# A change to a kernel

A Trainium2 kernel in Tile. Each change is traced through the code before it is run; then its result is given, and at the end why.

## The inputs

From the reference program:

~~~python
D_MODEL = 1024
BATCH = 1
SEQ = 256
DEPTH = 2
N_MIXERS = 2
N_SSM_LAYERS = (DEPTH + 1) // 2
N_ATT_LAYERS = DEPTH // 2
SSM_WIDTH = D_MODEL // 2
SSM_CH = 16
SSM_GROUPS = SSM_WIDTH // SSM_CH
SSM_STATE = 64
DT_MIN, DT_MAX = 1e-3, 1e-1
HEAD_DIM = 64
N_HEADS = D_MODEL // HEAD_DIM
N_KV_HEADS = N_HEADS // 4
KV_GROUP = N_HEADS // N_KV_HEADS
IDX_HEADS = max(4, D_MODEL // 128)
IDX_DIM = 64
TOPK_MAX = 256
Q_BLOCK = 128
ROPE_THETA = 10000.0
ATT_SPLITS = (N_HEADS * HEAD_DIM, N_KV_HEADS * HEAD_DIM, N_KV_HEADS * HEAD_DIM,
              IDX_HEADS * IDX_DIM, IDX_DIM, IDX_HEADS)
ATT_IN_COLS = sum(ATT_SPLITS)
D_FF = 4 * D_MODEL
NORM_EPS = 1e-6
DEPTH_2 = 1
SSD_EXPAND = 2
D_INNER = SSD_EXPAND * D_MODEL
SSD_HEAD_DIM = 64
SSD_HEADS = D_INNER // SSD_HEAD_DIM
SSD_GROUPS = 8
D_STATE = 128
SSD_CONV = 4
SSD_CHUNK = 128
SSD_CONV_DIM = D_INNER + 2 * SSD_GROUPS * D_STATE
SSD_NORM_GROUP = D_INNER // SSD_GROUPS
ATTN_WINDOWS = (128, 512, 2048)
ATTN_BLOCK = 128
def setup_inputs(seed=0):
    out = dict(first_inputs(seed))
    for name, value in second_inputs(seed + 1).items():
        if name != "x":
            out[name + "_2"] = value
    return out
def setup_inputs(seed=0):
    import zlib
    import numpy as np
    out = dict(_drawn_inputs(seed))
    spreads = {}
    factors = {'ssm_lam_re': 49.958,
     'norm1_g_2': 2.832,
     'ssd_conv_b_2': 8.0,
     'd_skip_2': 21.654,
     'ssd_norm_g_2': 4.318,
     'q_norm_g_2': 8.0,
     'k_norm_g_2': 8.0,
     'norm2_g_2': 3.214,
     'ffn_conv_b_2': 8.0}
    for name, (base, spread) in spreads.items():
        noise = np.random.default_rng([zlib.crc32(name.encode()), seed]).standard_normal(out[name].shape)
        drawn = base * np.exp(spread * noise) if base else spread * noise
        out[name] = __import__('jax').numpy.asarray(drawn.astype(out[name].dtype))
    for name, factor in factors.items():
        out[name] = (out[name] * factor).astype(out[name].dtype)
    return out
~~~

## The kernel

This version passes the check below. Parts that the changes do not touch are left out, as marked.

~~~python
import heapq
import math
from contextlib import ExitStack
import numpy as np
import concourse.bass as bass
import concourse.tile as tile
from concourse import mybir
from concourse._compat import with_exitstack
F32 = mybir.dt.float32
F32R = mybir.dt.float32r
I32 = mybir.dt.int32
BF16 = mybir.dt.bfloat16
AF = mybir.ActivationFunctionType
OP = mybir.AluOpType
AX = mybir.AxisListType
PSUM = bass.MemoryType.PSUM
T = 256
DM = 1024
KD = DM // 128
FF = 4096
WU = 1024
MAGIC = 12582912.0
NEG = -1e30
# ... lines 24 to 29 stand in the diff
MORE = 1
FF2 = 2816
NFT2 = FF2 // 128
@with_exitstack
def kernel_body(ctx: ExitStack, tc: tile.TileContext, d: dict, out: bass.AP, stages=None):
    nc = tc.nc
    act, dve, pe, pool = nc.scalar, nc.vector, nc.tensor, nc.gpsimd
    load, small = nc.sync.dma_start, nc.gpsimd.dma_start
    const = ctx.enter_context(tc.tile_pool(name="const", bufs=1))
    act_p = ctx.enter_context(tc.tile_pool(name="acts", bufs=1))
    nrm_p = ctx.enter_context(tc.tile_pool(name="nrm", bufs=2))
    sm_p = ctx.enter_context(tc.tile_pool(name="sm", bufs=4))
    raw_p = ctx.enter_context(tc.tile_pool(name="raw", bufs=4))
    w_p = ctx.enter_context(tc.tile_pool(name="w", bufs=8))
    ps_mm = ctx.enter_context(tc.tile_pool(name="ps_mm", bufs=4, space=PSUM))
    ps_acc = ctx.enter_context(tc.tile_pool(name="ps_acc", bufs=2, space=PSUM))
    ident = const.tile([128, 128], F32, name="ident")
    load(ident, d["c_ident"])
    x = act_p.tile([128, 2, DM], F32, name="x")
    def load_x():
        for h in range(2):
            load(x[:, h, :], d["x"][0, h * 128:(h + 1) * 128, :])
    mhalf = const.tile([128, 8], F32, name="mhalf")
    dve.memset(mhalf, -0.5)
    xTh = act_p.tile([128, 2, KD, 128], F32R, name="xTh")
    xTl = act_p.tile([128, 2, KD, 128], F32R, name="xTl")
    HS = (slice(0, 128), slice(128, 256))
    def mm_tile():
        return ps_mm.tile([128, 512], F32, tag="mm", name="mm")
    def acc_tile():
        return ps_acc.tile([128, 1024], F32, tag="acc", name="acc")
    clock = [0.0, 0]
    pend = []
# ... lines 63 to 69 left out
    def after(delay, fn):
        it = Later(clock[0] + delay, fn)
        clock[1] += 1
        heapq.heappush(pend, (it.due, clock[1], it))
        return it
# ... lines 75 to 78 left out
    def need(*items):
        for it in items:
            while it is not None and not it.done:
                due, _, nx = heapq.heappop(pend)
                clock[0] = max(clock[0], due)
                nx.run()
    def split(hi, lo, src):
        act.copy(hi, src)
# ... lines 87 to 90 left out
    stream = {"plan": [], "at": 0, "units": [], "sent": 0, "got": 0, "done": 0}
# ... lines 92 to 107 left out
        raw = raw_p.tile([128, WU], F32, tag="raw", name="raw")
        hi = wp.tile([128, WU], F32R, tag="wh", name="wh")
# ... lines 110 to 117 left out
    def planned(w, r0, nr, c0, ncol):
        per = WU // ncol
        for k in range(0, nr, per):
            m = min(per, nr - k)
            yield k, m, w[(r0 + k) * 128:(r0 + k + m) * 128, c0:c0 + ncol].rearrange("(k p) n -> p k n", p=128)
    def plan(w, r0, nr, c0, ncol):
        stage = stream["stage"]
        stream["plan"].append((id(w), r0, nr, c0, ncol))
        for k, m, src in planned(w, r0, nr, c0, ncol):
            stream["units"].append([src, None, None, stage, None])
    def block(w, r0, nr, c0, ncol):
        assert stream["plan"][stream["at"]] == (id(w), r0, nr, c0, ncol), (stream["plan"][stream["at"]], r0, nr, c0, ncol)
        stream["at"] += 1
        units = []
        per = WU // ncol
        for k in range(0, nr, per):
            m = min(per, nr - k)
            i = stream["got"]
            stream["got"] += 1
            while stream["sent"] <= i:
                send()
            wh, wl = stream["units"][i][1:3]
            units += [(k + j, wh[:, j, :], wl[:, j, :], j == m - 1) for j in range(m)]
        pump()
        return units
# ... lines 143 to 149 left out
    def tok_mms(dst, aTh, aTl, h, units, k0=0, first=True, last=True, final=None):
        n = units[0][1].shape[1]
        cuts = [(a, min(n, a + 512)) for a in range(0, n, 512)]
        for i, (k, wh, wl, end) in enumerate(units):
            for m, (lhs, rhs) in enumerate(((aTh, wh), (aTh, wl), (aTl, wh))):
                for a, b in cuts:
                    pe.matmul(dst[:, a:b], half(lhs, k0 + k, h), rhs[:, a:b],
                              start=first and i == 0 and m == 0, stop=last and i == len(units) - 1 and m == 2)
            if (h == 1) if final is None else final:
                consumed(end)
            tick(n * 0.00127)
    def feat_mms(dst, aTh, aTl, units, c0, final=False):
        for i, (k, wh, wl, end) in enumerate(units):
            for m, (lhs, rhs) in enumerate(((wh, aTh), (wh, aTl), (wl, aTh))):
                pe.matmul(dst.rearrange("p (h t) -> p h t", h=2), lhs[:, c0:c0 + 128], rhs[:, :, k, :],
# ... lines 165 to 168 left out
    def gain_rows(src):
        g = nrm_p.tile([128, DM], F32, tag="gain", name="gain", bufs=2)
        load(g, src.partition_broadcast(128))
        return g
    HALVES = (slice(0, 512), slice(512, 1024))
    squared = [None]
    def row_rstd(src):
        ss = sm_p.tile([128, 3], F32, tag="ss", name="ss")
        junk = nrm_p.tile([128, 512], BF16, tag="junk", name="junk", bufs=1)
        for i, cs in enumerate(HALVES):
            squared[0] = act.activation(junk, src[:, cs], AF.Square, accum_out=ss[:, i:i + 1])
# ... lines 180 to 184 left out
    def transposes(src, n=4):
        tp = mm_tile()
# ... lines 187 to 190 left out
    def to_T(hi, lo, src, h, nk, plain=None):
        for a in range(0, nk, 4):
            tv = transposes(src[:, a * 128:(a + 4) * 128]).rearrange("p (k t) -> p k t", t=128)
            if plain is not None:
                act.copy(plain[a // 4][:, :, HS[h]], tv)
            else:
                split(hi[:, h, a:a + 4, :], lo[:, h, a:a + 4, :], tv)
    def pre_norm(h, gain, delay, plain=None):
        r = row_rstd(x[:, h, :])
        xs = nrm_p.tile([128, DM], F32, tag="xs", name="xs")
        for cs in HALVES:
            dve.scalar_tensor_tensor(xs[:, cs], x[:, h, cs], r, gain[:, cs], OP.mult, OP.mult)
        xready[h] = after(delay, lambda: to_T(xTh, xTl, xs, h, KD, plain))
    xready = [None, None]
    def post_norm(h, acc, gain):
        r = row_rstd(acc)
        t = nrm_p.tile([128, DM], F32, tag="xs", name="pn_t")
        for cs in HALVES:
            dve.scalar_tensor_tensor(t[:, cs], acc[:, cs], r, gain[:, cs], OP.mult, OP.mult)
            dve.tensor_tensor(x[:, h, cs], x[:, h, cs], t[:, cs], OP.add)
    def add_x(h, acc, scale=None):
        for cs in HALVES:
            if scale is None:
                dve.tensor_tensor(x[:, h, cs], x[:, h, cs], acc[:, cs], OP.add)
            else:
                dve.scalar_tensor_tensor(x[:, h, cs], acc[:, cs], scale, x[:, h, cs], OP.mult, OP.add)
# ... lines 217 to 223 left out
    def mlp_plan(i):
        w1, w2 = W["mlp_w1"][i], W["mlp_w2"][i]
        for c in range(EARLY):
            plan(w1, 0, KD, c * 512, 512)
        for c in range(EARLY, NC):
            plan(w1, 0, KD, c * 512, 512)
            plan(w2, (c - EARLY) * 4, 4, 0, DM)
        plan(w2, (NC - EARLY) * 4, 4 * EARLY, 0, DM)
    def mlp(i, fin, hook):
        w1, w2 = W["mlp_w1"][i], W["mlp_w2"][i]
        acc = [acc_tile() for _ in range(2)]
        with tc.tile_pool(name=f"mlp{i}", bufs=2) as mp:
            def hid_tiles():
                return [mp.tile([128, 2, 4, 128], F32R, tag=t, name=t, bufs=3) for t in ("hh", "hl")]
            hid, hdl = {}, {}
            early = [block(w1, 0, KD, c * 512, 512) for c in range(EARLY)]
            for h in range(2):
                need(xready[h])
                for c in range(EARLY):
                    if h == 0:
                        hid[c] = hid_tiles()
                    ps = mm_tile()
                    tok_mms(ps, xTh, xTl, h, early[c])
                    r = relu2(mp, ps)
                    hdl[c, h] = after(2.0, lambda c=c, h=h, r=r: to_T(hid[c][0], hid[c][1], r, h, 4))
            for c in range(EARLY, NC):
                units = block(w1, 0, KD, c * 512, 512)
                hid[c] = hid_tiles()
                for b in range(0, 4, 2):
                    ps = mm_tile()
                    for e in range(2):
                        feat_mms(ps[:, e * T:(e + 1) * T], xTh, xTl, units, (b + e) * 128, b + e == 3)
# ... lines 256 to 258 left out
                units = block(w2, p * 4, 4, 0, DM)
                for h in range(2):
                    need(hdl.get((p, h)))
                    tok_mms(acc[h], *hid[p], h, units, 0, p == 0, False)
                if c == 4:
                    hook()
            units = block(w2, (NC - EARLY) * 4, 4 * EARLY, 0, DM)
            for h in range(2):
                for j in range(EARLY):
                    tok_mms(acc[h], *hid[NC - EARLY + j], h, [(k - 4 * j, a, b, e) for k, a, b, e in units[4 * j:4 * j + 4]],
                            0, False, j == EARLY - 1)
                fin(h, acc[h])
    def s5(hook):
        w_in, w_glu, w_out = d["ssm_w_in"][0], d["ssm_w_glu"][0], d["ssm_w_out"][0]
# ... lines 273 to 275 left out
        pp = st.enter_context(tc.tile_pool(name="s5", bufs=1, side="right"))
        rst = ExitStack()
        rp = rst.enter_context(tc.tile_pool(name="s5r", bufs=3, side="right"))
# ... lines 279 to 297 left out
        for c, nm in enumerate(("ssm_b_re", "ssm_b_im")):
            small(bnat[:, c], d[nm][0].rearrange("(s e) p c -> (e p) s c", e=2))
        cnat = wslot("wh").rearrange("p (c f e q) -> p c f e q", c=2, f=4, e=2)
        for c, nm in enumerate(("ssm_c_re", "ssm_c_im")):
# ... lines 302 to 305 left out
        for k in range(0, KD, 2):
            t = raw_p.tile([128, WU], F32, tag="raw", name="win")
            load(t.rearrange("p (k n) -> p k n", n=512),
                 w_in[k * 128:(k + 2) * 128, :].rearrange("(k p) n -> p k n", p=128))
# ... lines 310 to 316 left out
        tp = mm_tile()
# ... lines 318 to 325 left out
        need(*xready)
        def project(f):
            ps = mm_tile()
            for k in range(KD):
                pe.matmul(ps[:, :T], win[k][:, f * 128:(f + 1) * 128], xTf[k // 4][:, k % 4, :],
                          start=k == 0, stop=k == KD - 1)
            act.copy(u[:, f], ps[:, :T])
        def turn_C():
            for c in range(2):
                tp = mm_tile()
# ... lines 336 to 410 left out
        for c in range(2):
            tp = mm_tile()
# ... lines 413 to 415 left out
            act.copy(BT[:, c], tp.rearrange("p (f q) -> p f q", q=128))
# ... lines 417 to 420 left out
        def drive(i):
            bu = bus[i] = acc_tile().rearrange("p (e c t) -> p c e t", c=2, e=2)
# ... lines 423 to 461 left out
        def turn_in(i):
            bu, cs, sn = bus.pop(i), cosT[i], sinT[i]
            t1, t2, z1, z2, p3, p4 = prods[i] = [
                rp.tile([128, 2, T], F32, tag=f"r{n}", name=f"r{n}", bufs=2 if n in (2, 3) else 3) for n in range(6)]
            dve.tensor_tensor(t1, bu[:, 0], cs, OP.mult)
            dve.tensor_tensor(t2, bu[:, 1], sn, OP.mult)
            pool.tensor_tensor(t1, t1, t2, OP.add)
            dve.tensor_tensor(p3, bu[:, 1], cs, OP.mult)
            dve.tensor_tensor(p4, bu[:, 0], sn, OP.mult)
            pool.tensor_tensor(p3, p3, p4, OP.subtract)
        def turn_out(i):
            cs, sn = cosT[i], sinT[i]
# ... lines 474 to 478 left out
            dve.tensor_tensor(t1, z1, cs, OP.mult)
            dve.scalar_tensor_tensor(t2, z2, -1.0, sn, OP.mult, OP.mult)
            dve.tensor_tensor(p3, z1, sn, OP.mult)
            dve.tensor_tensor(p4, z2, cs, OP.mult)
            prods[i] = ((0, t1), (0, t2), (1, p3), (1, p4))
        def emit_y(i):
            f4 = i // 2
            if i % 2 == 0:
                yps[f4] = mm_tile()
            for e in range(2):
                s4, qs = rows(i, e)
                for n, (c, pr) in enumerate(prods[i]):
# ... lines 491 to 504 left out
        for i in range(8):
# ... lines 506 to 510 left out
            if i == 7:
                for g in (acc_tile(), acc_tile()):
                    gps += [g[:, cs] for cs in HALVES]
# ... lines 514 to 527 left out
        for h in range(2):
            acc = acc_tile()
            for k in range(4):
                for cs in HALVES:
                    pe.matmul(acc[:, cs], v[k][:, HS[h]], wo[k][:, cs], start=k == 0, stop=k == 3)
            tick(6.9)
            fin(h, acc)
        base_w["cap"] = 8
        st.close()
    def rope(dst, tmp, src, cos, sin, nh):
        cb = cos[:, None, :].to_broadcast([128, nh, 64])
        dve.tensor_tensor(dst, src, cb, OP.mult)
        for a, b in ((0, 32), (32, 0)):
            sb = sin[:, None, a:a + 32].to_broadcast([128, nh, 32])
            dve.tensor_tensor(tmp[:, :, a:a + 32], src[:, :, b:b + 32], sb, OP.mult)
        dve.tensor_tensor(dst, dst, tmp, OP.add)
    def heads(t):
        return t.rearrange("p (n e) -> p n e", e=64)
    def dsa_plan():
        w_in, w_out = W["att_w_in"][0], W["att_w_out"][0]
        for n in range(2):
            plan(w_in, 0, KD, 1536 + 292 * n, 292)
        for c0 in (1024, 0, 512):
            plan(w_in, 0, KD, c0, 512)
        plan(w_out, 0, KD, 0, DM)
    def dsa(hook):
        w_in, w_out = W["att_w_in"][0], W["att_w_out"][0]
        st = ExitStack()
        sp = st.enter_context(tc.tile_pool(name="dsa", bufs=1))
        rp = st.enter_context(tc.tile_pool(name="dsat", bufs=2))
        cosr = sp.tile([128, 2, 64], F32, name="cosr")
        sinr = sp.tile([128, 2, 64], F32, name="sinr")
        base = sp.tile([128, T], F32, name="base")
        load(cosr, d["c_cos"])
        load(sinr, d["c_sin"])
        load(base, d["c_base"])
        pj = sp.tile([128, 2, 584], F32, name="pj")
        wis = sp.tile([128, 2, 8], F32, name="wis")
# ... lines 566 to 569 left out
        kT = sp.tile([128, 4, T], F32, name="kT")
        qT = sp.tile([128, 2, 8, 128], F32, name="qT")
        NK = (128, 256)
        ti, tk, tq, tix = {}, {}, {}, {}
        def idx_T(h, io):
            iof = io.rearrange("p n e -> p (n e)")
            act.copy(qiT[:, h], transposes(iof[:, :512]).rearrange("p (j t) -> p j t", t=128))
            act.copy(kiT[:, HS[h]], transposes(iof[:, 512:640], 1)[:, :128])
            nk = NK[h]
            per = 512 // nk
            sco = rp.tile([128, T], F32, tag="sco", name="sco")[:, :nk]
            def scores(j0):
                need(*[ti[i] for i in range(h)])
                pss = [mm_tile().rearrange("p (j s) -> p j s", s=nk) for _ in range(2)]
                for j in range(j0, j0 + per):
                    for e in range(2):
                        es = slice(e * 64, e * 64 + 64)
                        pe.matmul(pss[e][:, j - j0, :], qiT[es, h, j, :], kiT[es, :nk], start=True, stop=True,
                                  tile_position=(e * 64, 0))
                clock[0] += per * 2 * nk * 0.0017
                rels = []
                for e in range(2):
                    rel = rp.tile([128, per, nk], F32, tag="PT", name="rel")
                    act.activation(rel, pss[e], AF.Relu)
                    rels.append(rel)
                for j in range(j0, j0 + per):
                    for e in range(2):
                        hd = 2 * j + e
                        w = wis[:, h, hd:hd + 1]
                        if hd == 0:
                            dve.tensor_scalar(sco, rels[e][:, j - j0], w, None, OP.mult)
                        else:
                            dve.scalar_tensor_tensor(sco, rels[e][:, j - j0], w, sco, OP.mult, OP.add)
            def topk(j0):
                scores(j0)
                bs = base[:, T - nk:]
                dve.scalar_tensor_tensor(sco, bs, 1e30, sco, OP.add, OP.add)
                m8 = rp.tile([128, 8], F32, tag="m8", name="m8")
                for _ in range(8):
                    dve.max(m8, sco)
                    dve.match_replace(sco, m8, sco, TAKEN)
                dve.tensor_scalar(sco, sco, TAKEN, 1e30, OP.is_equal, OP.mult)
                dve.tensor_tensor(bias[:, h, :nk], sco, bs, OP.add)
            if h == 0:
                tix[h] = after(1.5, lambda: topk(0))
            else:
                def first():
# ... lines 617 to 635 stand in the diff
                ps = mm_tile()
                tok_mms(ps, xTh, xTl, h, units)
                fn(h, ps)
        def on_kv(h, ps):
            act.copy(kv[:, h], ps)
            kr = rp.tile([128, 4, 2, 64], F32, tag="S", name="kr")
            kt = rp.tile([128, 4, 64], F32, tag="rt", name="kt", bufs=1)
            rope(kr[:, :, 0, :], kt, heads(kv[:, h, :256]), cosr[:, h], sinr[:, h], 4)
# ... lines 644 to 649 stand in the diff
                qt = rp.tile([128, 8, 64], F32, tag="rt", name="qt", bufs=1)
                rope(qr, qt, heads(ps), cosr[:, h], sinr[:, h], 8)
                tq[h, n] = after(3.6, lambda: act.copy(
                    qT[:, h, n * 4:n * 4 + 4],
                    transposes(qr.rearrange("p n e -> p (n e)")).rearrange("p (j t) -> p j t", t=128)))
            return fn
        oh, ol = xTh, xTl
        fins = {}
        def att(h, n):
            need(ti[h])
            while not tix[h].done:
                need(tix[h])
            need(tq[h, n // 2], *[tk[i] for i in range(h + 1)])
            nk = NK[h]
            aps = acc_tile().rearrange("p (e j s) -> p e j s", e=2, j=2)
            S = rp.tile([128, 4, T], F32, tag="S", name="S")[:, :, :nk]
            mx = rp.tile([128, 4], F32, tag="mx", name="mx")
            den = rp.tile([128, 4], F32, tag="den", name="den")
            for j in range(2):
                for e in range(2):
                    es = slice(e * 64, e * 64 + 64)
                    pe.matmul(aps[:, e, j, :nk], qT[es, h, 2 * n + j, :], kT[es, n, :nk], start=True, stop=True,
                              tile_position=(e * 64, 0))
            clock[0] += 4 * nk * 0.0017
            for j in range(2):
                for e in range(2):
                    i = 2 * j + e
                    dve.tensor_tensor_reduce(S[:, i], aps[:, e, j, :nk], bias[:, h, :nk], 1.0, -3e38,
                                             OP.add, OP.max, mx[:, i:i + 1])
            dve.tensor_scalar(mx, mx, -0.125, None, OP.mult)
            for i in range(4):
                act.activation(S[:, i], S[:, i], AF.Exp, scale=0.125, bias=mx[:, i:i + 1], accum_out=den[:, i:i + 1])
            dve.reciprocal(den, den)
            for i in range(4):
                dve.tensor_scalar(S[:, i], S[:, i], den[:, i:i + 1], None, OP.mult)
            def turn_P():
                PTs = []
                for s in range(nk // 128):
                    tp = mm_tile()
                    for i in range(4):
                        pe.transpose(tp[:, i * 128:(i + 1) * 128], S[:, i, s * 128:(s + 1) * 128], ident)
                    clock[0] += 0.44
                    PT = rp.tile([128, 2, 2, 128], F32, tag="PT", name="PT")
                    act.copy(PT, tp.rearrange("p (j e t) -> p j e t", j=2, e=2))
                    PTs.append(PT)
                def pv():
                    ops = mm_tile()
                    for s, PT in enumerate(PTs):
                        for e in range(2):
                            pe.matmul(ops[e * 64:e * 64 + 64, :256].rearrange("p (j t) -> p j t", j=2),
                                      kv[:, s, 256 + n * 64:256 + n * 64 + 64], PT[:, :, e, :],
                                      start=s == 0, stop=s == nk // 128 - 1, tile_position=(0, e * 64))
                    clock[0] += 0.5 * len(PTs)
                    split(oh[:, h, 2 * n:2 * n + 2, :], ol[:, h, 2 * n:2 * n + 2, :],
                          ops[:, :256].rearrange("p (j t) -> p j t", j=2))
                fins[h, n] = after(1.1, pv)
            fins[h, n] = after(3.2 + nk * 0.011, turn_P)
        def settle(h):
            for n in range(4):
# ... lines 709 to 715 stand in the diff
        for i, (h, n) in enumerate(((0, 0), (0, 1), (0, 2), (0, 3), (1, 0), (1, 1), (1, 2), (1, 3))):
            starts[h, n] = after((5.0, 9.0, 16.0, 19.0, 22.0, 27.0, 32.0, 37.0)[i], lambda h=h, n=n: att(h, n))
        tok_chunk(512, on_q(1))
        units = block(w_out, 0, KD, 0, DM)
        for h in range(2):
            settle(h)
            acc = acc_tile()
            tok_mms(acc, oh, ol, h, units)
            fin(h, acc)
        st.close()
    ZC, XC, DTC, QC, KC, VC, GSC, GAC = 0, 2048, 6144, 6176, 7712, 9248, 10784, 11808
    DENSE2 = (("z", 0), ("ga", 0), ("z", 1), ("ga", 1), ("z", 2), ("gs", 0), ("z", 3), ("gs", 1))
    COL2 = {"z": ZC, "ga": GAC, "gs": GSC}
    def mix2_plan():
        w_in, wsp, wap, wo = (W[n][0] for n in ("w_in_2", "w_ssd_proj_2", "w_attn_proj_2", "w_out_2"))
        for rd in range(2):
# ... lines 732 to 739 stand in the diff
        for nm, c in DENSE2:
            plan(w_in, 0, KD, COL2[nm] + c * 512, 512)
        for k0 in range(0, 16, 4):
            plan(wsp, k0, 4, 0, DM)
        plan(wo, 0, KD, 0, DM)
    def mix2(hook):
        w_in, wsp, wap, wo = (W[n][0] for n in ("w_in_2", "w_ssd_proj_2", "w_attn_proj_2", "w_out_2"))
        st = ExitStack()
        lp = st.enter_context(tc.tile_pool(name="m2l", bufs=1))
        dtcs = lp.tile([128, 2, 64], F32, name="dtcs")
        csT = lp.tile([32, 2, T], F32R, name="csT")
        dec = lp.tile([128, 32], F32, name="dec")
        cwb = lp.tile([128, 5, 32], F32, name="cwb")
        sng = lp.tile([128, 16], F32, name="sng")
        dsk = lp.tile([128, 16], F32, name="dsk")
        epsc = lp.tile([128, 1], F32, name="epsc")
        dve.memset(epsc, EPS)
        ga = lp.tile([128, 2, DM], F32, name="ga")
        xp = st.enter_context(tc.tile_pool(name="m2x", bufs=34))
        xbc = [xp.tile([128, T], F32, tag="f1k", name="xbc") for _ in range(32)]
        yst = ExitStack()
        yp = yst.enter_context(tc.tile_pool(name="m2y", bufs=1))
        yah = yp.tile([128, 2, 4, 128], F32R, name="yah")
        yal = yp.tile([128, 2, 4, 128], F32R, name="yal")
        def tok_chunk(c0, fn):
            units = block(w_in, 0, KD, c0, 512)
            for h in range(2):
                ps = mm_tile()
                tok_mms(ps, xTh, xTl, h, units)
                fn(h, ps)
        def feat_chunk(c0, fn):
            units = block(w_in, 0, KD, c0, 512)
            for b in range(0, 4, 2):
                ps = mm_tile().rearrange("p (b t) -> p b t", t=T)
                for e in range(2):
                    feat_mms(ps[:, e, :], xTh, xTl, units, (b + e) * 128, b + e == 3)
                fn(b, ps)
        def dt_part():
# ... lines 778 to 788 left out
            units = block(w_in, 0, KD, DTC, 128)
            ps = acc_tile()
            feat_mms(ps[:, :T], xTh, xTl, units, 0, True)
# ... lines 792 to 817 left out
            a, cs = v, m
# ... lines 819 to 821 left out
            for c in range(2):
                dve.tensor_tensor_scan(cs[:, HS[c]], one.to_broadcast([32, 128]), a[:, HS[c]], 0.0, OP.mult, OP.add)
            split(csT[:, 0], csT[:, 1], cs)
            dve.tensor_scalar(dt2[32:64], cs, -1.0, None, OP.mult)
            last = xbc[9][:32, :128]
            act.activation(last, cs[:, 0:128], AF.Exp, scale=-1.0, bias=cs[:, 127:128])
            def turn_dt():
                tp = mm_tile()
# ... lines 830 to 834 left out
            return after(25.0, turn_dt)
        def conv_chunk(c):
            def fn(b, ps):
                for e in range(2):
# ... lines 839 to 844 left out
                    th = cv_p.tile([128, T], F32, tag="th", name="th", bufs=1)
# ... lines 846 to 849 left out
        ap = ast.enter_context(tc.tile_pool(name="m2a", bufs=1))
        at_p = ast.enter_context(tc.tile_pool(name="m2at", bufs=2))
# ... lines 852 to 858 left out
        live = {}
        def attention(rd):
            qT, kT, v, fins = live[rd]
            psum = {}
            def item(h, hp, e):
# ... lines 864 to 866 left out
                sps = acc_tile()
                for g in range(3):
                    pe.matmul(sps[:, g * nh * 128:(g + 1) * nh * 128], qT[es, g * 2 + hp, HS[h]],
                              kT[es, g * 2 + hp, :nh * 128], start=True, stop=True, tile_position=(e * 64, 0))
                clock[0] += nb * 0.2
                P = at_p.tile([128, 768], F32, tag="P2", name="P2")[:, :nb * 128]
# ... lines 873 to 878 left out
                dve.reciprocal(mx[:, 1:2], mx[:, 1:2])
                dve.tensor_scalar(P, P, mx[:, 1:2], None, OP.mult)
                def turn_P():
                    PTs = []
                    for b0 in range(0, nb, 3):
                        tp = transposes(P[:, b0 * 128:(b0 + 3) * 128], 3)
                        PT = at_p.tile([128, 384], F32, tag="PT2", name="PT2")
                        act.copy(PT, tp[:, :384])
                        PTs.append(PT)
                    def pv():
                        if e == 0:
                            psum[h, hp] = mm_tile()
                        ops = psum[h, hp]
                        for b in range(nb):
                            g, s = divmod(b, nh)
                            c0 = (2 * hp + e) * 64
                            pe.matmul(ops[es, :128], v[:, s, g, c0:c0 + 64],
                                      PTs[b // 3][:, (b % 3) * 128:(b % 3 + 1) * 128],
                                      start=b == 0, stop=b == nb - 1, tile_position=(0, e * 64))
                        clock[0] += nb * 0.12
                        if e == 1:
                            split(yah[:, h, rd * 2 + hp, :], yal[:, h, rd * 2 + hp, :], ops[:, :128])
                    fins[h, hp, e] = after(1.0, pv)
                fins[h, hp, e] = after(2.6 + nb * 0.3, turn_P)
            for i in range(8):
                h, hp, e = i // 4, (i // 2) % 2, i % 2
                fins[h, hp, e] = after(1.0 + i * 5.0, lambda h=h, hp=hp, e=e: item(h, hp, e))
        def settle(fins):
            for k in list(fins):
                while not fins[k].done:
                    need(fins[k])
        for rd in range(2):
            qT = ap.tile([128, 6, T], F32, tag="qT2", name="qT2")
# ... lines 912 to 924 stand in the diff
                dst = (qT, kT)[w]
                qs = at_p.tile([128, 8, 64], F32, tag="P2", name="qs")
                ss = at_p.tile([128, 8], F32, tag="qss", name="qss")
                act.activation(qs, pv, AF.Square)
                dve.tensor_reduce(ss, qs, AX.X, OP.add)
                rr = at_p.tile([128, 8], F32, tag="qrr", name="qrr")
                dve.tensor_scalar(ss, ss, 1.0 / 64, EPS, OP.mult, OP.add)
                pool.tensor_tensor(rr, ss, mhalf, OP.pow)
                dve.tensor_tensor(qs, pv, rr[:, :, None].to_broadcast([128, 8, 64]), OP.mult)
                def turn():
                    tp = transposes(qs.rearrange("p n e -> p (n e)"))
# ... lines 936 to 952 stand in the diff
            for c in range(4):
                conv_chunk(4 * (1 - rd) + c)
            if rd == 0:
                need(dtl)
                settle(live[0][3])
        settle(live[1][3])
        ast.close()
        units = block(wap, 0, 4, 0, DM)
        for h in range(2):
            acc = acc_tile()
            tok_mms(acc, yah, yal, h, units)
            act.copy(ga[:, h], acc)
        yst.close()
        hook()
        gp = st.enter_context(tc.tile_pool(name="m2g", bufs=1))
        gs = gp.tile([128, 2, DM], F32, name="gs")
        yh, yl = {}, {}
        sst = ExitStack()
        sp = sst.enter_context(tc.tile_pool(name="m2s", bufs=1))
        stp = sst.enter_context(tc.tile_pool(name="m2st", bufs=1))
        sel = sp.tile([32, 32], F32R, name="sel")
        act.copy(sel, ident[:32, :32])
        late = sp.tile([128, T], F32, name="late")
        load(late, d["c_late"])
        lateb = sp.tile([128, T], BF16, name="lateb")
        dve.tensor_copy(lateb, late)
        identb = sp.tile([128, 128], BF16, name="identb")
        dve.tensor_copy(identb, ident)
        ones = sp.tile([128, 1], F32, name="ones")
        dve.memset(ones, 1.0)
        zs, gl = {}, {}
        def group(g):
            BT, CT = xbc[16 + g], xbc[24 + g]
            R = acc_tile().rearrange("p (h c l) -> p h c l", h=4, c=2)
            RE = mm_tile().rearrange("p (h l) -> p h l", h=4)
# ... lines 988 to 999 left out
            tp = mm_tile()
# ... lines 1001 to 1003 left out
            cb = mm_tile()
# ... lines 1005 to 1013 left out
            act.copy(Bt, cb[:, 256:384])
# ... lines 1015 to 1017 left out
            for c in range(2):
# ... lines 1019 to 1022 left out
                Ms.append(M)
            def state():
                pps = mm_tile()
                pe.matmul(pps[:, :256], Bt, Xd.rearrange("p h q -> p (h q)"), start=True, stop=True)
                clock[0] += 0.45
                act.copy(prev, heads(pps[:, :256]))
                gl[g] = after(LAG_OUT, outputs)
            def outputs():
                if g not in zs:
                    gl[g] = after(1.0, outputs)
                    return
                yps = mm_tile().rearrange("p (f c l) -> p f c l", f=2, c=2)
# ... lines 1035 to 1053 left out
                gl[g] = after(LAG_SQ, lambda: sums(y, sq))
            def sums(y, sq):
                ps = mm_tile()
# ... lines 1057 to 1063 left out
                gl[g] = after(LAG_RS, lambda: norm(y, rs, ps))
# ... lines 1065 to 1074 left out
            gl[g] = after(LAG_ST, state)
        def gate(nm, c):
            def fn(h, ps):
                cs = HALVES[c]
                if nm == "gs":
                    act.activation(gs[:, h, cs], ps, AF.Tanh, scale=0.5)
                else:
                    t = stp.tile([128, 512], F32, tag="gt", name="gt")
                    act.activation(t, ps, AF.Tanh, scale=0.5)
                    dve.scalar_tensor_tensor(ga[:, h, cs], t, 1.0, ga[:, h, cs], OP.add, OP.mult)
            tok_chunk(COL2[nm] + c * 512, fn)
        def z_chunk(c):
            z = stp.tile([128, 4, T], F32, tag="z2", name="z2", bufs=2)
# ... lines 1088 to 1092 left out
        def wait_group(g):
            while not gl[g].done:
                need(gl[g])
        for g, (nm, c) in enumerate(DENSE2):
            if g:
                wait_group(g - 1)
            gl[g] = after(LAG_IN, lambda g=g: group(g))
# ... lines 1100 to 1103 left out
        need(gl[7])
        acc = [acc_tile() for _ in range(2)]
        merged = {}
        for k0 in range(0, 16, 4):
            units = block(wsp, k0, 4, 0, DM)
# ... lines 1109 to 1111 left out
            for h in range(2):
                tok_mms(acc[h], yh, yl, h, units, k0, k0 == 0, k0 == 12)
                if k0 == 12:
                    for cs in HALVES:
                        dve.scalar_tensor_tensor(gs[:, h, cs], gs[:, h, cs], 1.0, acc[h][:, cs], OP.add, OP.mult)
                        dve.tensor_tensor(gs[:, h, cs], gs[:, h, cs], ga[:, h, cs], OP.add)
                    merged[h] = after(3.0, lambda h=h: to_T(xTh, xTl, gs[:, h], h, KD))
        units = block(wo, 0, KD, 0, DM)
        for h in range(2):
            need(merged[h])
            acc = acc_tile()
            tok_mms(acc, xTh, xTl, h, units)
            fin(h, acc)
        st.close()
    NI = NFT2 // 2
    def ffn2_plan():
        wu, wd = W["w_up_2"][0], W["w_down_2"][0]
        for i in range(NI):
            for hf in range(2):
                plan(wu, 0, KD, hf * FF2 + i * 256, 256)
            if i >= EARLY:
                plan(wd, 2 * (i - EARLY), 2, 0, DM)
        plan(wd, 2 * (NI - EARLY), 2 * EARLY, 0, DM)
    def ffn2(hook):
        wu, wd = W["w_up_2"][0], W["w_down_2"][0]
        st = ExitStack()
        fp = st.enter_context(tc.tile_pool(name="ffn2", bufs=1))
        ft_p = st.enter_context(tc.tile_pool(name="ffn2t", bufs=2))
# ... lines 1140 to 1145 left out
        acc = [acc_tile() for _ in range(2)]
# ... lines 1147 to 1155 left out
        def gated(av):
            act.activation(av[0], av[0], AF.Silu)
            dve.tensor_tensor(av[0], av[0], av[1], OP.mult)
            hh = ft_p.tile([128, 2, 2, 128], F32R, tag="hh2", name="hh2", bufs=3)
            hl = ft_p.tile([128, 2, 2, 128], F32R, tag="hl2", name="hl2", bufs=3)
            split(hh, hl, av[0].rearrange("p b (h t) -> p h b t", h=2))
            return hh, hl
        early = [[block(wu, 0, KD, hf * FF2 + i * 256, 256) for hf in range(2)] for i in range(EARLY)]
        pre = [fp.tile([128, 4, T], F32, name=f"pre{i}") for i in range(EARLY)]
        tp = mm_tile()
# ... lines 1166 to 1169 left out
        for h in range(2):
            need(xready[h])
            for i in range(EARLY):
                ps = mm_tile()
                for hf in range(2):
                    tok_mms(ps[:, hf * 256:(hf + 1) * 256], xTh, xTl, h, early[i][hf])
                tk = ft_p.tile([128, 512], F32, tag="tk", name="tk")
                act.copy(tk, ps)
                def turn(h=h, i=i, tk=tk):
                    act.copy(pre[i][:, :, HS[h]], transposes(tk).rearrange("p (b t) -> p b t", t=128))
                    if h == 1:
                        hid[i] = gated([conv(hf, i, pre[i][:, 2 * hf:2 * hf + 2]) for hf in range(2)])
                hdl[i, h] = after(1.4, turn)
        def down(p):
            units = block(wd, 2 * p, 2, 0, DM)
            for h in range(2):
                tok_mms(acc[h], *hid[p], h, units, 0, p == 0, False)
        for i in range(EARLY, NI):
            av = []
            units = [block(wu, 0, KD, hf * FF2 + i * 256, 256) for hf in range(2)]
            for hf in range(2):
                ps = mm_tile().rearrange("p (b t) -> p b t", t=T)
                for e in range(2):
                    feat_mms(ps[:, e, :], xTh, xTl, units[hf], e * 128, e == 1)
                av.append(conv(hf, i, ps))
            hid[i] = gated(av)
            if i == EARLY:
                need(*hdl.values())
            down(i - EARLY)
        units = block(wd, 2 * (NI - EARLY), 2 * EARLY, 0, DM)
        for h in range(2):
            for j in range(EARLY):
                tok_mms(acc[h], *hid[NI - EARLY + j], h, [(k - 2 * j, a, b, e) for k, a, b, e in units[2 * j:2 * j + 2]],
                        0, False, j == EARLY - 1)
            fin(h, acc[h])
# ... lines 1205 to 1208 left out
    W = {n: [d[n][j] for j in range(d[n].shape[0])] for n in (
# ... lines 1210 to 1223 left out
    def fin(h, acc):
        name, nxt = now["name"], now["next"]
        with tc.high_priority(URGENT):
            if name in post_g:
                post_norm(h, acc, now["post"])
            else:
                add_x(h, acc, 0.5 if name == "mix2" else None)
# ... lines 1231 to 1245 left out
    def widen(w, name):
        if w["pool"] is None and w["cap"]:
            w["pool"] = wide.enter_context(tc.tile_pool(name=name, bufs=w["cap"]))
# ... lines 1249 to 1251 left out
    for i, name in enumerate(todo):
# ... lines 1253 to 1260 left out
def _constants():
# ... lines 1262 to 1274 left out
    for dil in (1, 4, 16):
        ok = (k <= q) & ((q - k) % dil == 0) & (q - k <= 128 * dil)
        blocks.append(np.where(ok, 0.0, NEG).reshape(128, 2, 128))
    c["c_mask2"] = np.stack(blocks, 1)
    return {n: np.ascontiguousarray(a, dtype=np.float32) for n, a in c.items()}
# ... lines 1280 to 1284 left out
def kernel(**inputs):
# ... lines 1286 to 1292 left out
    for name, a in data.items():
# ... lines 1294 to 1300 left out
~~~

## The check

Each version is built for the chip and then run in the instruction-level simulator with its race detector on. The run must end, and the outputs must be finite and agree with the reference within bounds. A version can fail by a data race, a semaphore race, a deadlock, NaN or inf, wrong values, a read of memory that it has not written, or a refusal by the build. The simulator fills memory that was never written with NaN and refuses most reads of bytes that still belong to an earlier tile. Tile gives a tile its slot at its first write; tiles of one tag take their slots in the order in which the code first writes them, while other ready work may be reordered; a deadlock over slots is found when the kernel is built. The race detector takes semaphore waits and drains, with what follows from them, as order. Queue order serves between TensorE's matmuls and transposes, except in the row-tile case below; on another engine it does not order a compute instruction's write after an earlier compute instruction's read, whatever the distance. It also counts as data races, when nothing orders them, two engines on one PSUM bank and 32-partition quadrant, reads included; two matmuls from different row tiles of one tiling mode into one bank and quadrant; and two Pool instructions in which different Q7 cores both read or both write the same 16 partitions, the cores being counted from each operand's start partition. A wait on an engine's compute instruction covers its earlier compute instructions. Most reads of SBUF or PSUM bytes last written under another tensor's name are refused, padding included.

## Change 1, to the kernel above

~~~diff
--- before.py
+++ after.py
@@ -24,6 +24,7 @@
 TAKEN = -3e38
 EPS = 1e-6
 URGENT = 1000
+LEAD = 4
 DEFER = -100
 LAG_IN, LAG_ST, LAG_OUT, LAG_SQ, LAG_RS = 0.0, 2.2, 3.5, 3.2, 1.6
 QK_LAG = 10.0
@@ -617,19 +618,6 @@
                     scores(0)
                     tix[h] = after(2.0, lambda: topk(2))
                 tix[h] = after(1.5, first)
-        units = [block(w_in, 0, KD, 1536 + 292 * n, 292) for n in range(2)]
-        for h in range(2):
-            need(xready[h])
-            for n in range(2):
-                ps = mm_tile()
-                tok_mms(ps[:, :292], xTh, xTl, h, units[n])
-                act.copy(pj[:, h, 292 * n:292 * n + 292], ps[:, :292])
-            dve.tensor_scalar(wis[:, h], pj[:, h, 576:584], 8 ** -0.5 * 64 ** -0.5, None, OP.mult)
-            io = rp.tile([128, 10, 64], F32, tag="S", name="io")
-            it = rp.tile([128, 9, 64], F32, tag="rt", name="it", bufs=1)
-            rope(io[:, :9], it, heads(pj[:, h, :576]), cosr[:, h], sinr[:, h], 9)
-            act.copy(io[:, 9], io[:, 8])
-            ti[h] = after(4.5, lambda h=h, io=io: idx_T(h, io))
         def tok_chunk(c0, fn):
             units = block(w_in, 0, KD, c0, 512)
             for h in range(2):
@@ -644,6 +632,23 @@
             act.copy(kr[:, :, 1, :], kr[:, :, 0, :])
             tk[h] = after(3.0, lambda: act.copy(
                 kT[:, :, HS[h]], transposes(kr.rearrange("p n a e -> p (n a e)")).rearrange("p (j t) -> p j t", t=128)))
+        units = [block(w_in, 0, KD, 1536 + 292 * n, 292) for n in range(2)]
+        kv_units = block(w_in, 0, KD, 1024, 512)
+        for h in range(2):
+            need(xready[h])
+            for n in range(2):
+                ps = mm_tile()
+                tok_mms(ps[:, :292], xTh, xTl, h, units[n])
+                act.copy(pj[:, h, 292 * n:292 * n + 292], ps[:, :292])
+            dve.tensor_scalar(wis[:, h], pj[:, h, 576:584], 8 ** -0.5 * 64 ** -0.5, None, OP.mult)
+            io = rp.tile([128, 10, 64], F32, tag="S", name="io")
+            it = rp.tile([128, 9, 64], F32, tag="rt", name="it", bufs=1)
+            rope(io[:, :9], it, heads(pj[:, h, :576]), cosr[:, h], sinr[:, h], 9)
+            act.copy(io[:, 9], io[:, 8])
+            ti[h] = after(4.5, lambda h=h, io=io: idx_T(h, io))
+            ps = mm_tile()
+            tok_mms(ps, xTh, xTl, h, kv_units)
+            on_kv(h, ps)
         def on_q(n):
             def fn(h, ps):
                 qr = rp.tile([128, 8, 64], F32, tag="S", name="qr")
@@ -709,7 +714,6 @@
                 need(starts[h, n])
                 while not fins[h, n].done:
                     need(fins[h, n])
-        tok_chunk(1024, on_kv)
         tok_chunk(0, on_q(0))
         hook()
         starts = {}
@@ -732,8 +736,8 @@
             for i, c0 in enumerate((QC, KC, VC)):
                 for g in range(3):
                     plan(w_in, 0, KD, c0 + g * 512 + rd * 256, 256)
-                if rd == 0 and i == 0:
-                    plan(w_in, 0, KD, DTC, 128)
+                    if rd == 0 and 3 * i + g == LEAD - 1:
+                        plan(w_in, 0, KD, DTC, 128)
             for c in range(4):
                 plan(w_in, 0, KD, XC + (4 * (1 - rd) + c) * 512, 512)
         plan(wap, 0, 4, 0, DM)
@@ -912,13 +916,18 @@
             kT = ap.tile([128, 6, T], F32, tag="kT2", name="kT2")
             v = ap.tile([128, 2, 3, 256], F32, tag="v2", name="v2")
             turned = []
-            def proj(c0, gs, rd=rd):
-                units = {g: block(w_in, 0, KD, c0 + g * 512 + rd * 256, 256) for g in gs}
-                pss = {g: mm_tile().rearrange("p (h n) -> p h n", h=2) for g in gs}
+            def proj(*chunks, rd=rd):
+                units = [block(w_in, 0, KD, c0 + g * 512 + rd * 256, 256) for c0, g in chunks]
+                if len(chunks) > 2:
+                    acc = acc_tile()
+                    pss = [acc[:, cs] for cs in HALVES] + [mm_tile() for _ in chunks[2:]]
+                else:
+                    pss = [mm_tile() for _ in chunks]
+                pss = [ps.rearrange("p (h n) -> p h n", h=2) for ps in pss]
                 for h in range(2):
                     need(xready[h])
-                    for g in gs:
-                        tok_mms(pss[g][:, h], xTh, xTl, h, units[g])
+                    for ps, un in zip(pss, units):
+                        tok_mms(ps[:, h], xTh, xTl, h, un)
                 return pss
             def qk(w, g, ps, qT=qT, kT=kT):
                 pv = ps.rearrange("p h (n e) -> p (h n) e", e=64)
@@ -936,17 +945,19 @@
                     act.activation(dst[:, g * 2:g * 2 + 2].rearrange("p j (h t) -> p h j t", h=2),
                                    tp.rearrange("p (h j t) -> p h j t", h=2, j=2), AF.Identity, scale=gq[:, w:w + 1])
                 turned.append(after(QK_LAG, turn))
-            if rd == 0:
-                for g, ps in proj(QC, (0, 1, 2)).items():
-                    qk(0, g, ps)
-                dtl = dt_part()
-            else:
-                for g in range(3):
-                    qk(0, g, proj(QC, (g,))[g])
-            for g in range(3):
-                qk(1, g, proj(KC, (g,))[g])
-            for g in range(3):
-                act.copy(v[:, :, g, :], proj(VC, (g,))[g])
+            chunks = [(QC, g) for g in range(3)] + [(KC, g) for g in range(3)] + [(VC, g) for g in range(3)]
+            for i in range(9):
+                w, g = divmod(i, 3)
+                if rd == 0 and i < LEAD:
+                    if i:
+                        continue
+                    for j, ps in enumerate(proj(*chunks[:LEAD])):
+                        qk(j // 3, j % 3, ps)
+                    dtl = dt_part()
+                elif w < 2:
+                    qk(w, g, proj(chunks[i])[0])
+                else:
+                    act.copy(v[:, :, g, :], proj(chunks[i])[0])
             need(*turned)
             live[rd] = (qT, kT, v, {})
             attention(rd)
~~~

### Trace

1. The diff, in order.
- A constant `LEAD = 4`.
- dsa: the index-projection block moves below `tok_chunk` and `on_kv`. `kv_units` (columns 1024..1535) is fetched before the h loop, and each h now also runs a K/V projection and `on_kv(h, ps)`. Touches tags `mm`, `S`, `rt` and the weight slots.
- dsa: `tok_chunk(1024, on_kv)` goes away.
- `mix2_plan`: DTC is planned after chunk number 3, not after the three QC chunks.
- `proj` takes a list of chunks. With more than two it uses one `acc` tile as two halves plus `mm` tiles.
- The mix2 driver: four lead chunks, then `dt_part`, then five single chunks in round 0; nine singles in round 1.

2. Plan order against block order. dsa plans 1536, 1828, 1024, 0, 512, and the new body blocks the same sequence. For mix2, `3 * i + g == LEAD - 1` holds at i=1, g=0, giving QC0, QC1, QC2, KC0, DTC, KC1, KC2, VC0..2. The body blocks four chunks, then DTC, then i=4..8. Both match, so the assert in `block` holds.

3. dsa weight units. 292 columns give `per` = 3, so 8 k-rows make 3 units, 6 for two blocks. 512 columns give `per` = 2, so 4 more. Ten units are live until h=1, while `w_p` has `bufs=8`. Do ten fit? The choice of `wp` in `send`, and the caps behind `widen`, stand in left-out lines, so an extra pool may serve this stage. The question stays open and cannot carry the verdict alone.

4. dsa tag `S`, two slots: io0, kr0, io1, kr1, then qr. `ti[0]` is due 4.5 after io0. The K/V `tok_mms` ticks 8 * 512 * 0.00127 = 5.2, so `idx_T(0)` is emitted inside it. `tk[0]`, due 3.0 after kr0, falls in the h=1 index matmuls (5.9). Each `S` tile has had its reader emitted before the tile two later is written. `rt` has one slot and its users finish immediately in `rope`. `kv`, `kT` and `pj` are written by the same helpers before `att` reads them. This closes.

5. `proj` operands. `HALVES` cuts the 1024-column acc tile into two 2 KiB banks, one per chunk. Each chunk has shape [128, 2, 256]. The h=1 `start` clears the bits of its bank after the h=0 group has stopped, and the Trainium skill (PSUM) says only bits are cleared, not data. No partial sum is lost. `qk(j // 3, j % 3, ps)` yields (0,0), (0,1), (0,2), (1,0), which is right.

6. Lead evacuation in round 0. Each `qk` does `qs = at_p.tile([128, 8, 64], F32, tag="P2", name="qs")`, and `at_p` has `bufs=2`. Its PSUM source is read by `act.activation(qs, pv, AF.Square)` and by the multiply that writes `qs`. `qs` is read last by `turn`, deferred by `QK_LAG = 10.0`. Four `qk` calls occur at the same clock t:
- qs0 and qs1 take the two P2 slots and read the acc halves, so the acc tile is released.
- qs2 needs qs0 to be free, hence the transposes of turn0. qs3 needs turn1.
- pss[2] and pss[3], both `mm` tiles, stay held until qs2 and qs3 can be written.

Can turn0 get its own `mm` tile, from `transposes`?

7. The order of `mm` first writes after t. `dt_part` uses an acc tile for its matmuls; its printed `turn_dt` comes at +25. The `tick` of `feat_mms` is left out, but three matmuls of 256 columns per k-row at the rate of `tok_mms` give 8 * 0.325 = 2.6. The KC1 projection adds 2 * 8 * 256 * 0.00127 = 5.2, reaching t+7.8. KC1's `qk` needs a fifth qs, blocked behind turn2. The KC2 projection then writes its `mm` tile at t+7.8, and turn0 falls due at t+10, inside KC2's ticks. `need(xready[h])` pops nothing, since both are done. The `mm` sequence is therefore pss2, pss3, KC1, KC2, tp0.

8. Slots of `ps_mm`, `bufs=4`: pss2, pss3, KC1 and KC2 fill all four.
- pss2 is freed after qs2 is written, which waits for turn0's transposes.
- Those write tp0, the fifth `mm` tile, which waits for one of the four.
- KC1 and KC2 wait on qs4 and qs5, which lie further behind.

Could reordering help? Tiles of one tag are first written in code order, so tp0 cannot precede KC2's tile, nor qs3 precede qs2. The circle is turn0 -> mm slot -> pss2 -> qs2 -> P2 slot -> turn0.

9. The same count on the old code, which passes: three lead chunks. pss0 and pss1 are released through qs0 and qs1, and pss2 is held. `dt_part` then KC0 reach t+7.8, and KC1 is open at t+10. Held are pss2, KC0 and KC1, so tp0 takes the fourth slot, qs0 is freed and the chain unwinds. The model agrees with the passing version, which had no spare slot. The fourth lead chunk adds one more held `mm` tile.

10. How sensitive is it to left-out lines? turn0 would be emitted before KC2's first write only if `dt_part` advanced the clock by at least 4.8 rather than about 2.6, or popped the pending heap. No printed line of it does either.

11. Round 1: singles. QC0 and QC1 use the two P2 slots and release their `mm` tiles, and turn0 is emitted in QC2's ticks with slots free. This closes, as do the VC copies, which use no `qs`.

12. Weighing. No new race or unwritten read appears; the operands are legal. The slot circle of steps 6 to 8 rests on printed counts apart from one tick, and it would be found while slots are assigned. The ten live weight units of step 3 could give the same kind of failure, earlier in the program. The forecast is a deadlock over slots at build.

Verdict before the run: it deadlocks (chance of passing: 17 in 100).

### Result

The version deadlocked.

~~~text
DeadlockException: Deadlock detected!
Tile qs_5681 (needed by I-5683, InstActivation from kernel.py::937) is waiting for a slot of tag 'P2' of pool 'm2at' (bufs=2); all of that tag's slots are held by qs_5665, qs_5673.
Tile mm_5863 (needed by I-5864, InstMatmult from kernel.py::189) is waiting for a slot of tag 'mm' (without tag= or offset=, a tile's tag is its name) of pool 'ps_mm' (bufs=4); all of that tag's slots are held by mm_5409, mm_5410, mm_5772, mm_5841.
Tile wh_5978 (needed by I-5981, InstTensorCopy from kernel.py::87) is waiting for a slot of tag 'wh' (without tag= or offset=, a tile's tag is its name) of pool 'w' (bufs=8); all of that tag's slots are held by wh_5624, wh_5642, wh_5660, wh_5732, wh_5810, wh_5828, wh_5903, wh_5921.
Tile raw_6113 (needed by I-6116, InstDMACopy from kernel.py::112) is waiting for a slot of tag 'raw' (without tag= or offset=, a tile's tag is its name) of pool 'raw' (bufs=4); all of that tag's slots are held by raw_5977, raw_5995, raw_6039, raw_6063.
If the tiles on a line above must be live at the same time, raise bufs= for their tag or give some of them another tag.
  line 1308, in kernel: with _tile.TileContext(nc) as tc:
~~~

## Trying a fix

Steps 6 to 8 found it: qs_5681 is qs2, behind qs0 and qs1 (qs_5665, qs_5673); mm_5863 is tp0, behind pss2, pss3, KC1 and KC2 (mm_5409, mm_5410, mm_5772, mm_5841). A repair must emit the lead turns before those single chunks claim the `mm` slots.

~~~diff
--- before.py
+++ after.py
@@ -955,4 +955,5 @@
                         qk(j // 3, j % 3, ps)
                     dtl = dt_part()
+                    need(*turned)
                 elif w < 2:
                     qk(w, g, proj(chunks[i])[0])
~~~

At the new `need`, only pss2 and pss3 hold `mm` slots, so tp0 and tp1 fit; their reads free qs0 and qs1, then qs2 and qs3 release pss2 and pss3, and tp2 and tp3 follow. KC1 and KC2 find `P2` slots that can be freed. No tile is added. The clock moves to t+10 before KC1, which shifts later emissions, and left-out lines or a fault hidden behind the deadlock remain the risk. Chance of passing: 86 in 100.

The patched version passed the check.

The pass confirms that the circle is gone and that the check finds no second fault behind it; the patched version was not run on a chip. The patch cures it but orders more than needed: "A repair must emit the lead turns before those single chunks" is too strong, since by the printed counts turn0 before KC2's tile is enough. In the code's order the lead turns now stand before KC1's matmuls, where `QK_LAG` had put them among KC2's.

## Why change 1 failed

The rule, from the check's text: tiles of one tag are first written in code order, and a held slot is not reused. A deferred reader therefore cannot run when earlier tiles of its own tile's tag hold every slot and all of them wait, directly or through another pool, for that reader. Before the change the three lead chunks left one held `mm` tile fewer, so the fourth slot remained for the first transpose.

On a chip. The build stops while the instructions are being ordered, so no program exists and nothing reaches a chip.

The trace in hindsight. The forecast was right, and steps 6 to 8, which decided it, hold. Recounted: 8 * 0.325 = 2.6, plus 5.2, gives 7.8, below 10. Step 10's margin, 10 - 5.2 = 4.8, also holds; the patched version pops the heap there, the second way out that the step named.

Step 4 slips on `pj`: the projection loop writes it with its own `act.copy`, no helper does, and the printed `att` does not read it; its printed readers are the `wis` scaling and `rope`. Nothing in the verdict rests on that.

Step 7 rested on the left-out tick in `feat_mms`; the result agrees with it. Step 3 left open whether 6 + 4 = 10 weight units fit; the patched version keeps those dsa lines and passes, so that doubt closes.

To carry over. When a change adds a tile before a deferred reader, or moves either of them, list every slot held, in each pool concerned, at the moment the deferred work first writes its own tile. Compare the delay with the clock at which later tiles of that tag are written.
